# A change to a kernel

A Trainium2 kernel in Tile. Each change is traced through the code before it is run; then its result is given, and at the end why.

## The inputs

From the reference program:

~~~python
D_MODEL = 1024
BATCH = 1
SEQ = 1024
DEPTH = 1
GRID_W = 64
CTX_LEN = 256
D_BRANCH = D_MODEL // 2
NA_HEAD_DIM = 64
NA_HEADS = D_BRANCH // NA_HEAD_DIM
WIN_ROWS = 8
WIN_COLS = 16
Q_COLS = 16
BAND_COLS = min(Q_COLS + WIN_COLS, GRID_W)
SHORT_CONV_W = 3
CONF_CONV_W = 31
N_BRANCH = 3
EPS = 1e-6
NEG_INF = -1e30
A_Q = 0 * D_BRANCH
A_K = 1 * D_BRANCH
A_V = 2 * D_BRANCH
A_Z = 3 * D_BRANCH
B_B = 4 * D_BRANCH
B_C = 5 * D_BRANCH
B_V = 6 * D_BRANCH
B_Z = 7 * D_BRANCH
C_GLU = 8 * D_BRANCH
C_Z = 10 * D_BRANCH
GATES = 11 * D_BRANCH
D_IN = GATES + N_BRANCH * D_MODEL
kernel_name = 'hybrid_na_shortconv_conformer_dit'
_drawn_inputs = setup_inputs
def setup_inputs(seed: int = 0) -> dict:
    key = jax.random.key(seed)
    ks = jax.random.split(key, 20)
    def nrm(k, shape, scale):
        return jax.random.normal(k, shape, jnp.float32) * scale
    return {
        'x': nrm(ks[0], (BATCH, SEQ, D_MODEL), 1.0),
        'c': nrm(ks[1], (BATCH, D_MODEL), 1.0),
        'ctx': nrm(ks[2], (BATCH, CTX_LEN, D_MODEL), 1.0),
        'c_ctx': nrm(ks[3], (D_MODEL,), 1.0),
        'norm_g': 1.0 + nrm(ks[4], (DEPTH, D_MODEL), 0.05),
        'w_ada': nrm(ks[5], (DEPTH, D_MODEL, 3 * D_MODEL), D_MODEL ** -0.5),
        'b_ada': nrm(ks[6], (DEPTH, 3 * D_MODEL), 0.02),
        'w_in': nrm(ks[7], (DEPTH, D_MODEL, D_IN), D_MODEL ** -0.5),
        'q_norm_g': 1.0 + nrm(ks[8], (DEPTH, NA_HEAD_DIM), 0.05),
        'k_norm_g': 1.0 + nrm(ks[9], (DEPTH, NA_HEAD_DIM), 0.05),
        'rpb': nrm(ks[10], (DEPTH, NA_HEADS, 2 * WIN_ROWS - 1, 2 * WIN_COLS - 1), 0.1),
        'conv_short_w': nrm(ks[11], (DEPTH, SHORT_CONV_W, D_BRANCH), SHORT_CONV_W ** -0.5),
        'conv_conf_w': nrm(ks[12], (DEPTH, CONF_CONV_W, D_BRANCH), CONF_CONV_W ** -0.5),
        'conv_conf_b': nrm(ks[13], (DEPTH, D_BRANCH), 0.02),
        'ln_conf_g': 1.0 + nrm(ks[14], (DEPTH, D_BRANCH), 0.05),
        'ln_conf_b': nrm(ks[15], (DEPTH, D_BRANCH), 0.02),
        'w_out_a': nrm(ks[16], (DEPTH, D_BRANCH, D_MODEL), D_BRANCH ** -0.5),
        'w_out_b': nrm(ks[17], (DEPTH, D_BRANCH, D_MODEL), D_BRANCH ** -0.5),
        'w_out_c': nrm(ks[18], (DEPTH, D_BRANCH, D_MODEL), D_BRANCH ** -0.5),
        'w_o': nrm(ks[19], (DEPTH, D_MODEL, D_MODEL), D_MODEL ** -0.5),
    }
def setup_inputs(seed=0):
    import zlib
    import numpy as np
    out = dict(_drawn_inputs(seed))
    spreads = {}
    factors = {'ctx': 3.369,
     'q_norm_g': 8.0,
     'k_norm_g': 8.0,
     'rpb': 49.503,
     'conv_conf_b': 8.0,
     'ln_conf_g': 7.172,
     'ln_conf_b': 27.228}
    for name, (base, spread) in spreads.items():
        noise = np.random.default_rng([zlib.crc32(name.encode()), seed]).standard_normal(out[name].shape)
        drawn = base * np.exp(spread * noise) if base else spread * noise
        out[name] = __import__('jax').numpy.asarray(drawn.astype(out[name].dtype))
    for name, factor in factors.items():
        out[name] = (out[name] * factor).astype(out[name].dtype)
    return out
~~~

## The kernel

This version passes the check below. Parts that the changes do not touch are left out, as marked.

~~~python
from contextlib import ExitStack
import concourse.bass as bass
import concourse.tile as tile
from concourse import mybir
from concourse._compat import with_exitstack
from concourse.masks import make_identity
F32 = mybir.dt.float32
F32R = mybir.dt.float32r
BF16 = mybir.dt.bfloat16
AF = mybir.ActivationFunctionType
ALU = mybir.AluOpType
AX = mybir.AxisListType
PSUM = bass.MemoryType.PSUM
DRAM = bass.MemoryType.DRAM
P = 128
D = 1024
KT = 8
S = 1024
L = 256
EPS = 1e-6
HD = 64
IMG_W = 48
TYPE_OFF = (0, 288, 672)
MASK_N = 960
QB = 8
SPAN = 384
KINDS = ((TYPE_OFF[1], 3, 0, 0), (TYPE_OFF[0], 2, 0, SPAN), (TYPE_OFF[2] + 96, 2, 1, SPAN + 256))
FIRST_COL = (0, 8, 0)
BIAS_AT = (SPAN, 0, SPAN + 256)
SLOTS = 20
WARM = 4
BETWEEN = 2
NT = 2
ROWS = 15
LAG = 3
EARLY = 6
BEHIND = 4
RAW1 = 6
GATED = 7
CTX_AT = (8, 3, 3, 3)
@with_exitstack
def tile_hybrid(ctx: ExitStack, tc, x, xT, cx, cond, crow, ng, w_ada, b_ada, wqkv, wz,
# ... lines 43 to 45 left out
    cst = ctx.enter_context(tc.tile_pool(name="cst", bufs=1))
    hp_pool = ctx.enter_context(tc.tile_pool(name="hT", bufs=1, reuse_waits="tile"))
    edge = ctx.enter_context(tc.tile_pool(name="edge", bufs=1, side="right"))
    edge.tile([P, 32], F32, name="edge")
    rp = ctx.enter_context(tc.tile_pool(name="rp", bufs=6, side="right"))
    wctx = ExitStack()
    wp = wctx.enter_context(tc.tile_pool(name="w", bufs=9, side="right"))
    dram = ctx.enter_context(tc.tile_pool(name="dram", bufs=1, space=DRAM))
    mctx = ExitStack()
    ps_m = mctx.enter_context(tc.tile_pool(name="ps_m", bufs=2, space=PSUM))
    ps_q = mctx.enter_context(tc.tile_pool(name="ps_q", bufs=1, space=PSUM))
    small = cst.tile([P, 56], F32, name="pad0")
    ident = cst.tile([P, P], F32, name="ident")
    make_identity(nc, ident)
    half_neg = cst.tile([P, 8], F32, name="half_neg")
    pool.memset(half_neg, -0.5)
    def const(src, shape, name):
        t = cst.tile(shape, F32, name=name)
        nc.sync.dma_start(t, src)
        return t
    def rsqrt_mean(dst, ss, n, k):
        pool.tensor_scalar(out=dst, in0=ss, scalar1=1.0 / n, scalar2=EPS, op0=ALU.mult, op1=ALU.add)
        state["pow"] = pool.tensor_tensor(out=dst, in0=dst, in1=half_neg[:, :k], op=ALU.pow)
    def split_chunk(src, n, lo_eng, raw=None):
        wp = state["wp"]
        if raw is None:
            raw = wp.tile([P, 384], F32, tag="wr", name="wr", bufs=3)
            nc.sync.dma_start(raw[:, :n], src)
        hi = wp.tile([P, 384], F32R, tag="wh", name="wh")
        act.copy(hi[:, :n], raw[:, :n])
        lo = wp.tile([P, 384], F32R, tag="wl", name="wl")
        lo_eng.tensor_tensor(out=lo[:, :n], in0=raw[:, :n], in1=hi[:, :n].bitcast(F32), op=ALU.subtract)
        return hi, lo
    def load_w(src, kts, lo_eng):
        parts = []
        for k0 in range(0, kts, 3):
            n = min(3, kts - k0)
            hi, lo = split_chunk(src[:, k0 * P : (k0 + n) * P], n * P, lo_eng)
            for i in range(n):
                parts.append((hi[:, i * P : (i + 1) * P], lo[:, i * P : (i + 1) * P]))
        return parts
    def mm3(ps, terms):
        n = len(terms)
        for i, (ah, al, bh, bl) in enumerate(terms):
            pe.matmul(ps, ah, bh, start=i == 0, stop=False)
            pe.matmul(ps, ah, bl, start=False, stop=False)
            pe.matmul(ps, al, bh, start=False, stop=i == n - 1)
    def qkv_weights(hp):
        return [split_chunk(wqkv[hp, :, k * 384 : (k + 1) * 384], 384, (dve, pool)[k % 2]) for k in range(KT)]
    vd = [dram.tile([S, P], F32, name=f"vd{i}") for i in range(4)]
    yad = [dram.tile([P, S], F32, name=f"yad{i}") for i in range(4)]
    ud = [dram.tile([P, S], F32, name=f"ud{i}") for i in range(4)]
    zad = [dram.tile([P, S], F32, name=f"zad{i}") for i in range(4)]
    zbd = [dram.tile([P, S], F32, name=f"zbd{i}") for i in range(4)]
    ysd = [dram.tile([P, S], F32, name=f"ysd{i}") for i in range(4)]
    zcd = [dram.tile([P, S], F32, name=f"zcd{i}") for i in range(4)]
    cvd = [dram.tile([P, S], F32, name=f"cvd{i}") for i in range(4)]
    gd = [dram.tile([P, S], F32, name=f"gd{i}") for i in range(3 * KT)]
    td = [[dram.tile([P, 512], F32, name=f"td{i}{j}") for j in range(4)] for i in range(4)]
    ZA, BG, CG, BV, BZ, CA, CGL, CZ, GT = 0, 4, 8, 12, 16, 20, 24, 28, 32
    B512 = [slice(0, 512), slice(512, 1024)]
    p1d, c11d = {}, {}
    gate_no = [KT + k for k in range(KT)] + list(range(KT)) + [2 * KT + k for k in range(KT)]
    def pairs():
        g = iter(gate_no)
        two_gates = lambda: ("gate", next(g), next(g))
        for i in range(4):
            if i % 2 == 0:
                yield "bz", i, i + 1
            yield "b_start", i, None
            yield two_gates()
            yield "b_end", i, next(g)
        for i in range(4):
            yield ("cz", i, i + 1) if i % 2 == 0 else ("za", i - 1, i)
            yield two_gates()
# ... lines 121 to 124 left out
    def lead(n):
        kind, i, _ = plan[n]
        return {"bz": BZ, "b_start": CG, "gate": GT, "b_end": BG, "cz": CZ, "za": ZA}[kind] + i
    state = {"wp": wp}
    qg8 = cst.tile([P, 1], F32, name="qg8")
    kgn = cst.tile([P, 1], F32, name="kgn")
    def qkv(hp, w=None, cts=None, first=(), mid=None):
        w = w or qkv_weights(hp)
        qT = a1.tile([P, QB, P], F32, tag="qT", name="qT")
        kT = a1.tile([P, 8, P], F32, tag="kT", name="kT")
        kcT = a1.tile([P, L], F32, tag="kcT", name="kcT")
        tms = []
        def image(ts):
            for t in ts:
# ... lines 139 to 141 left out
                else:
                    ps = ps_m.tile([P, 512], F32, tag="m", name="ps")
                    mm3(ps[:, :384], [(hcols(0, k, sl), hcols(1, k, sl), w[k][0], w[k][1]) for k in range(KT)])
                tm = a1.tile([P, 256], F32, tag="tm", name="tm", bufs=5)
                raw = a1.tile([P, 384], F32, tag="raw", name="raw", bufs=3)
# ... lines 147 to 150 left out
                if t % 4 == 3:
                    hf = t // 4
                    ps = ps_q.tile([P, 512], F32, tag="q", name="psq")
# ... lines 154 to 157 left out
                    ps = ps_q.tile([P, 512], F32, tag="q", name="psk")
# ... lines 159 to 163 left out
        def values():
            vb = a1.tile([P, 8, P], F32, tag="vb", name="vb")
            vsrc = vd[hp].rearrange("(r j c) d -> j r c d", r=16, j=8, c=8)
            for j in range(8):
                state["vb"] = nc.sync.dma_start(vb[:, j, :], vsrc[j])
            return vb
        def context():
            if not state["vc"]:
                a1.tile([P, 2 * L], F32R, tag="cht", name="cht", bufs=4)
            state["vc"] = 1
            vc = [a1.tile([P, 2, P], F32R, tag=f"vc{h}", name="vc") for h in range(2)]
            pc = [ps_m.tile([P, 512], F32, tag="m", name="psc"), ps_q.tile([P, 512], F32, tag="q", name="psc")]
            for k in range(KT):
                if cts:
                    cht = cts[k // 2][:, k % 2]
                else:
                    cht = a1.tile([P, 2 * L], F32R, tag="cht", name="cht", bufs=4)
# ... lines 181 to 188 left out
            pst_ = ps_q.tile([P, 512], F32, tag="q", name="pskc")
            raws = []
            for t in range(2):
                tm = a1.tile([P, 256], F32, tag="tm", name="tmc", bufs=5)
                raw = a1.tile([P, 384], F32, tag="raw", name="rawc", bufs=3)
# ... lines 194 to 217 left out
        state[hp] = (qT, kT, kcT, vb, vc)
    def norm(ps, dst, n):
        sq = a1.tile([P, 256], F32, tag="sqh", name="sqh", bufs=1)
        state["sq"] = act.activation(sq[:, : n * HD], ps, AF.Square)
        ss = cst.tile([P, 4], F32, tag="ssh", name="ssh", bufs=3)
        state["red"] = dve.tensor_reduce(out=ss[:, :n], in_=sq[:, : n * HD].rearrange("p (h d) -> p h d", d=HD), axis=AX.X, op=ALU.add)
        rsqrt_mean(ss[:, :n], ss[:, :n], HD, n)
        dve.tensor_tensor(out=dst.rearrange("p (h d) -> p h d", d=HD), in0=ps.rearrange("p (h d) -> p h d", d=HD),
                          in1=ss[:, :n].rearrange("p (h o) -> p h o", o=1).broadcast_to([P, n, HD]), op=ALU.mult)
    hlf = [[hp_pool.tile([P, 2, 512], F32R, name=f"ha{k}") for k in range(KT)]]
    def hcols(part, k, sl):
        o = sl.start // 512
        return hlf[o][k][:, part, sl.start - o * 512 : sl.stop - o * 512]
    chd = dram.tile([KT, P, 2 * L], F32, name="chd")
    def tmp(name="tmp"):
        return rp.tile([P, 512], F32, tag="tmp", name=name)
    mkd = dram.tile([2, P, MASK_N], F32, name="mkd")
    rpd = dram.tile([8, HD, 16, IMG_W], F32, name="rpd")
    def eight_columns():
        nc.sync.dma_start(mkd.rearrange("w (h c) n -> h w (c n)", c=8), mask.rearrange("h (r w c) n -> (h r) w (c n)", w=2, c=8))
        nc.sync.dma_start(rpd.rearrange("a (r c) k m -> (a r) (c k m)", c=8),
                          rpbs.rearrange("a (r w c) k m -> w (a r) (c k m)", w=2, c=8)[0])
    a1ctx = ExitStack()
    a1 = a1ctx.enter_context(tc.tile_pool(name="a1", bufs=1))
    AB = cst.tile([P, 2, KT, 2], F32, name="AB")
    state["vc"] = 0
    def glu(i):
        for _ in glu_steps(i, lambda src: load_w(src, KT, pool), lambda name: ps_m.tile([P, 512], F32, tag="m", name=name)):
            pass
# ... lines 247 to 262 left out
    with tc.tile_pool(name="st", bufs=1) as st, tc.tile_pool(name="ps_t", bufs=1, space=PSUM) as pst:
        zr = rp.tile([P, 512], F32R, tag="tmp", name="zr")
        dve.tensor_copy(zr, half_neg[:, 0:1].broadcast_to([P, 512]))
        warm = pst.tile([P, 512], F32, tag="t", name="warm", bufs=NT)
        for i in range(WARM):
            pe.matmul(warm, zr[:, :P], zr, start=True, stop=True)
        def row4k(name, dt=F32):
            return st.tile([P, D], dt, tag="row", name=name, bufs=ROWS)
        def four(t):
            return t.rearrange("p (a b n) -> p a b n", a=2, b=2)
        def two(t):
            return t.rearrange("p (a n) -> p a n", a=2)
        cond_t = const(cond, [P, KT, 2], "cond_t")
        ab = cst.tile([P, 2, KT, 2], F32, name="ab")
        act.activation(cond_t, cond_t, AF.Silu)
        def silu_rows(i, banks=None):
            r = st.tile([P, D], F32, name=("sc", "sc1")[i])
            for h in range(2):
                ps = banks[h] if banks else pst.tile([P, 512], F32, tag="t", name="c_ps", bufs=NT)
                for k in range(4):
                    state["c_ps"] = pe.transpose(out=ps[:, k * P : k * P + P], in_=cond_t[:, 4 * h + k, i : i + 1].broadcast_to([P, P]), identity=ident)
                with tc.issue_after(state["sq0"].ins) if i else ExitStack():
                    if i or h:
                        act.copy(r[:, B512[h]], ps)
                    else:
                        dve.tensor_copy(r[:, B512[h]], ps)
            return four(r)
        def load_w_ada(k, js=(0, 1)):
            ws = []
            for j in js:
                w = four(hp_pool.tile([P, D], F32, tag=f"hb{7 - 2 * k - j}", name="wada") if 2 * k + j < EARLY else row4k("wada"))
                nc.sync.dma_start(w, four(w_ada[1 - j, k]))
                ws.append(w)
            return ws
        def load_x(src, t, x_):
            nc.sync.dma_start(x_, four(src[t * P : (t + 1) * P, :]))
            return x_
        def normed(xt, eng=dve, behind=None):
            sq = st.tile([P, 2, 2, 256], BF16, tag="sq", name="sq")
            n = state["x"] = state.get("x", -1) + 1
            ss, rs = small[:, n : n + 1], small[:, 10 + n : 11 + n]
            state["xsq"] = act.activation(sq, xt, AF.Square, accum_out=ss)
            rsqrt_mean(rs, ss, D, 1)
            with tc.issue_after(state[behind].ins) if behind else ExitStack():
                if eng is act:
                    state["xs"] = act.activation(xt, xt, AF.Identity, scale=rs)
                else:
                    eng.tensor_scalar(out=xt, in0=xt, scalar1=rs, scalar2=None, op0=ALU.mult)
            return xt
        def modulated(k, tiles, i, hi, lo, on=act, sub=dve):
            n = len(tiles) * P
            pt = pst.tile([P, 512], F32, tag="t", name="xT_ps", bufs=NT)
            for j, xt in enumerate(tiles):
                ins = pe.transpose(out=pt[:, j * P : (j + 1) * P], in_=xt[:, k // 4, k % 4 // 2, k % 2 * P : k % 2 * P + P], identity=ident)
                if k == 0 and tiles is x0:
                    with tc.issue_after(ins.ins):
                        busy(BETWEEN)
            a, b = AB[:, i, k, 0:1], AB[:, i, k, 1:2]
            act.activation(hi, pt[:, :n], AF.Identity, bias=b, scale=a)
            xh = st.tile([P, 512], F32, tag="xh", name="xh", bufs=3)
            if on is act:
                ins = act.activation(xh[:, :n], pt[:, :n], AF.Identity, bias=b, scale=a)
                if n == 512:
                    state["xh"] = ins
            else:
                dve.tensor_scalar(out=xh[:, :n], in0=pt[:, :n], scalar1=a, scalar2=b, op0=ALU.mult, op1=ALU.add)
            sub.tensor_tensor(out=lo, in0=xh[:, :n], in1=hi.bitcast(F32), op=ALU.subtract)
        sc = silu_rows(0)
# ... lines 331 to 337 left out
        x0 = [load_x(x, t, four(a1.tile([P, D], F32, tag=("qT", "kT", "vb")[t], name="xt")) if t < 3 else four(row4k("xt"))) for t in range(4)]
        wa[0] += load_w_ada(0, (1,))
        first = [ps_m.tile([P, 512], F32, tag="m", name="ps") for t in range(2)]
        first += [pst.tile([P, 512], F32, tag="k", name="ps", bufs=3) for t in range(3)]
        first.append(ps_q.tile([P, 512], F32, tag="q", name="ps"))
        dx = small[:, 36:52].rearrange("p (k j) -> p k j", j=2)
        w0 = []
        def image_ada(k):
            junk = st.tile([P, 2, 2, 256], BF16, tag="junk", name="junk", bufs=1)
            for j in range(2):
                d, t = small[:, 20 + 2 * k + j : 21 + 2 * k + j], AB[:, 0, k, j : j + 1]
                state["ada"] = dve.scalar_tensor_tensor(out=junk, in0=wa[k][j], scalar=1.0, in1=sc, op0=ALU.mult, op1=ALU.mult, accum_out=d)
                state[f"ada{j}"] = dve.tensor_scalar(out=t, in0=d, scalar1=ab[:, 0, k, j : j + 1], scalar2=None if j else ab[:, 1, k, 0:1],
                                  op0=ALU.add, **({} if j else {"op1": ALU.mult}))
        def ctx_ada(i):
            k, j = i // 2, i % 2
            if i < EARLY:
                w = four(row4k("wada"))
                nc.sync.dma_start(w, four(w_ada[1 - j, k]))
            else:
                w = wa[k][j]
            junk = st.tile([P, 2, 2, 256], BF16, tag="junk", name="junk", bufs=1)
            dve.scalar_tensor_tensor(out=junk, in0=w, scalar=1.0, in1=scx, op0=ALU.mult, op1=ALU.mult, accum_out=dx[:, k, j : j + 1])
        def busy(n):
            for _ in range(n):
                pe.matmul(first[0], zr[:, :P], zr, start=True, stop=True)
        with tc.issue_after(state["c_ps"].ins):
            busy(2 * WARM)
        image_ada(0)
        for n, xt in enumerate(x0):
            normed(xt, behind=f"ada{n // 3}")
        state["sq0"] = state["xsq"]
        with tc.issue_after(state["c_ps"].ins):
            scx = silu_rows(1, first[4:])
        x1 = []
        def outer(k, ts):
            for t in ts:
                o, sl = first[t][:, :384], slice(t * P, t * P + P)
                pe.matmul(o, hcols(0, k, sl), w0[k][0], start=k == 0, stop=False)
                pe.matmul(o, hcols(0, k, sl), w0[k][1], start=False, stop=False)
                pe.matmul(o, hcols(1, k, sl), w0[k][0], start=False, stop=k == KT - 1)
        gated = []
        def load_rows(src, quarters=None):
            if quarters:
                hi, lo = ([t[:, i] for t in quarters[2 * n : 2 * n + 2] for i in range(2)] for n in range(2))
            else:
                hi, lo = ([t[:, o : o + 256] for o in range(0, D, 256)] for t in (row4k("ghi", F32R), row4k("glo", F32R)))
            for o in range(4):
                raw = wp.tile([P, 384], F32, tag="wr", name="wr", bufs=3)
                state["rows"] = nc.sync.dma_start(raw[:, :256], src[:, o * 256 : o * 256 + 256])
                with tc.issue_after(state["xs"].ins):
                    act.copy(hi[o], raw[:, :256])
                dve.tensor_tensor(out=lo[o], in0=raw[:, :256], in1=hi[o].bitcast(F32), op=ALU.subtract)
            return [(hi[k // 2][:, k % 2 * P : k % 2 * P + P], lo[k // 2][:, k % 2 * P : k % 2 * P + P]) for k in range(KT)]
        hlf.append([])
        def second(k):
            hlf[1].append(hp_pool.tile([P, 2, 512], F32R, tag=f"hb{k}", name=f"hb{k}"))
            modulated(k, x1, 0, hcols(0, k, slice(512, 768)), hcols(1, k, slice(512, 768)))
            outer(k, (4, 5))
        for k in range(KT):
            raw = tmp("wraw")[:, :384]
            nc.sync.dma_start(raw, wqkv[0, :, k * 384 : k * 384 + 384])
            if k:
                wa.append(load_w_ada(k))
                image_ada(k)
            w0.append([wp.tile([P, 384], F32R, tag=t, name=t) for t in ("wh", "wl")])
            act.copy(w0[k][0], raw)
            with tc.issue_after(state["ada"].ins):
                dve.tensor_tensor(out=w0[k][1], in0=raw, in1=w0[k][0].bitcast(F32), op=ALU.subtract)
            modulated(k, x0, 0, hcols(0, k, B512[0]), hcols(1, k, B512[0]))
            outer(k, range(4))
            if k == 2:
                x1 += [normed(load_x(x, t, four(row4k("xt"))), act) for t in (4, 5)]
            if k >= LAG:
                second(k - LAG)
            if k == KT - 1:
                x2 = [normed(load_x(x, t, four(row4k("xt"))), act, "xh") for t in (6, 7)]
            if k == GATED:
                gated.append(load_rows(wz[CGL], [a1.tile([P, 2, 256], F32R, tag="cht", name="grow", bufs=4) for _ in range(4)]))
# ... lines 417 to 423 left out
        def rest_image():
            for k in range(KT):
                modulated(k, x2, 0, hcols(0, k, slice(768, S)), hcols(1, k, slice(768, S)), (act, dve)[k % 2])
        rest_image()
        with tc.issue_after(state["ada"].ins):
            for i in late:
                ctx_ada(i)
        xc = [normed(load_x(cx, t, four(row4k("xt"))), (dve, act)[t]) for t in range(2)]
        pool.tensor_tensor(out=dx, in0=dx, in1=ab[:, 0], op=ALU.add)
        pool.tensor_tensor(out=AB[:, 1], in0=dx, in1=ab[:, 1], op=ALU.mult)
        ch0 = []
        def context_h():
            for k in range(0, KT, 2):
                c = two(row4k("ch0", F32R))
                for i in range(2):
                    modulated(k + i, xc, 1, c[:, i, :L], c[:, i, L:], dve, pool)
                state["chd"] = nc.sync.dma_start(chd[k : k + 2].rearrange("k p n -> p k n"), c.bitcast(F32))
                ch0.append(c)
        def middle():
            g = glu_steps(0, lambda src: gated.pop() if gated else load_rows(src), lambda name: pst.tile([P, 512], F32, tag="k", name=name, bufs=3))
            for c in (0, 1, 0):
                context_h() if c else next(g, None)
            with tc.issue_after(state["rows"].ins):
                eight_columns()
        w1raw = []
        for k in range(0, RAW1, 2):
            r = row4k("w1raw")
            nc.sync.dma_start(r[:, :768], wqkv[1, :, k * 384 : k * 384 + 768])
            w1raw += [r[:, :384], r[:, 384:768]]
        qkv(0, w0, ch0, first, middle)
        w1 = [split_chunk(wqkv[1, :, k * 384 : k * 384 + 384], 384, (dve, pool)[k % 2], w1raw[k] if k < RAW1 else None)
              for k in range(KT)]
    with tc.tile_pool(name="at", bufs=1, reuse_waits="tile") as at, \
            tc.tile_pool(name="ps_s", bufs=1, space=PSUM) as ps_s, \
            tc.tile_pool(name="ps_p", bufs=2, space=PSUM) as ps_p:
        mk = at.tile([P, 768], BF16, name="mk")
# ... lines 460 to 466 left out
        for h in range(2):
            t = at.tile([P, SPAN + 512], F32, name=f"bias{h}")
# ... lines 469 to 472 left out
        for h in range(2):
            t = at.tile([P, QB, P], F32R, name=f"qlz{h}")
# ... lines 475 to 477 left out
        phl = [at.tile([P, SLOTS, P], F32R, name=n) for n in ("phi", "plo")]
        def stacks(hp, h):
# ... lines 480 to 482 left out
            qd = at.tile([P, QB, P], F32R, tag=f"qd{h}", name="qd")
            ql = qlz[h]
            ks = at.tile([P, 8, P], F32R, tag=f"ks{h}", name="ks")
            kc = at.tile([P, L], F32R, tag=f"kc{h}", name="kc")
            vs = at.tile([P, 8, P], F32R, tag=f"vs{h}", name="vs")
# ... lines 488 to 497 left out
        def bias_of(head):
            t = biases[head % 2]
            for r0 in (0, 6):
                img = at.tile([P, 320], F32, tag="img", name="img", bufs=2)[:, : 6 * IMG_W].rearrange("p (r m) -> p r m", m=IMG_W)
# ... lines 502 to 513 left out
        def near(b):
            return max(0, b - 1), min(QB, b + 2)
        def scores(b0, qd, ql, ks, kc, bias):
            sc = ps_s.tile([P, 2, L], F32, tag="sc", name="sc")
            mn = cst.tile([P, 8], F32, tag="mn", name="mn", bufs=4)
# ... lines 519 to 523 left out
            for i in range(2):
# ... lines 525 to 528 left out
                sl = ps_s.tile([P, 512], F32, tag="sl", name="sl")
                pe.matmul(sl[:, :n], qd[:, b], ks[:, j0:j1], start=True, stop=False)
                pe.matmul(sl[:, :n], ql[:, b], ks[:, j0:j1], start=False, stop=True)
                pt = at.tile([P, SPAN + L], F32, tag="pt", name="pt", bufs=4)
# ... lines 533 to 543 left out
        def turned(srcs, hi, lo, dims):
            pp = ps_p.tile([P, 512], F32, tag="pp", name="pp")
            for c, src in enumerate(srcs):
                pe.transpose(out=pp[:, c * P : c * P + P], in_=src, identity=ident)
            v = pp[:, : len(srcs) * P].rearrange("p (c n) -> p c n", c=dims)
            act.copy(hi, v)
            dve.tensor_tensor(out=lo, in0=v, in1=hi.bitcast(F32), op=ALU.subtract)
        def attend(hp):
            ya = at.tile([P, 16, 64], F32, tag="ya", name="ya", bufs=1)
            for h in range(2):
                bias = bias_of(2 * hp + h)
                with tc.issue_after(state["exp"].ins) if hp == 0 and h else ExitStack():
                    qd, ql, ks, kc, vs, vc = stacks(hp, h)
                hs = slice(h * HD, h * HD + HD)
                os = slice(HD - h * HD, P - h * HD)
                for half in range(2):
                    q0, k0 = 4 * half, 3 * half
                    py = ps_s.tile([P, 512], F32, tag="py", name="py")
                    sent = []
                    def weigh(w, s0, s1, o, last=False):
                        for part in phl:
                            state["py"] = pe.matmul(py[:, o * P : (o + s1 - s0) * P], w, part[:, s0:s1].rearrange("p s n -> p (s n)"),
                                                    start=not sent, stop=last and part is phl[1], skip_group_check=True)
                            sent.append(1)
                    def keys(j):
                        a, b = max(q0, j - 1), min(q0 + 4, j + 2)
                        s0 = 2 * (j - k0) + a - q0
                        weigh(vs[:, j], s0, s0 + b - a, a - q0)
# ... lines 572 to 594 left out
        def quarter_bank():
            state["qb"] = state.get("qb", 0) + 1
            if state["qb"] % 3 == 0:
                return ps_q.tile([P, 512], F32, tag="q", name="qps")
            return ps_m.tile([P, 512], F32, tag="m", name="qps")
        def quarter_part(part, n, w, ps):
            for k in range(4 * part, 4 * part + 4):
                wh, wl = w[k]
                bh, bl = hcols(0, k, B512[0]), hcols(1, k, B512[0])
                pe.matmul(ps, wh, bh, start=k == 0, stop=False, skip_group_check=True)
                pe.matmul(ps, wh, bl, start=False, stop=False, skip_group_check=True)
                pe.matmul(ps, wl, bh, start=False, stop=k % 4 == 3, skip_group_check=True)
            kind, i, _ = plan[n]
            t = tmp("quarter")
            if part == 0:
                p1d[n] = dst = dram.tile([P, 512], F32, name=f"p1d{n}")
# ... lines 611 to 614 left out
            else:
                c11d[n] = dst = dram.tile([P, 512], F32, name=f"c11d{n}")
                act.copy(t, ps)
            nc.sync.dma_start(dst, t)
        def first_quarters(ns):
            begun = None
            for n in (*ns, None):
                new = None
                if n is not None:
                    new = n, load_w(wz[lead(n)], KT, pool), quarter_bank()
                    quarter_part(0, *new)
                if begun:
                    quarter_part(1, *begun)
                begun = new
        def h_sums(j):
            def whole(o, k):
                t = tmp("hsum")
                pool.tensor_tensor(out=t, in0=hlf[o][k][:, 0].bitcast(F32), in1=hlf[o][k][:, 1].bitcast(F32), op=ALU.add)
                return t
            def less(i, a, b):
                pool.tensor_tensor(out=b, in0=a, in1=b, op=ALU.subtract)
                nc.sync.dma_start(td[i][j], b)
            t1, b12 = whole(0, j), whole(1, j)
# ... lines 638 to 666 left out
    tp = ctx.enter_context(tc.tile_pool(name="tp", bufs=1, reuse_waits="tile"))
    sctx = ExitStack()
    sp = sctx.enter_context(tc.tile_pool(name="sp", bufs=1, reuse_waits="tile"))
# ... lines 670 to 673 left out
    def s512(name, tag="s", bufs=5, dt=F32):
        return sp.tile([P, 512], dt, tag=tag, name=name, bufs=bufs)
    def split(hi, lo, src, eng):
        act.copy(hi, src)
        eng.tensor_tensor(out=lo, in0=src, in1=hi.bitcast(F32), op=ALU.subtract)
    def sub(eng, dst, a, b):
        eng.tensor_tensor(out=dst, in0=a, in1=b, op=ALU.subtract)
    def pair(t):
        return t[:, 0], t[:, 1]
# ... lines 683 to 685 left out
    T = [[pair(tp.tile([P, 2, 512], F32R, tag=f"T{i}", name=f"T{i}", bufs=4)) for j in range(4)] for i in (1, 2, 3)]
    T4 = [pair(hlf[1][j]) for j in range(4)]
    def load_t(blocks, i):
        for j in range(4):
            hi, lo = blocks[j]
            nc.sync.dma_start(lo.bitcast(F32), td[i][j])
            split(hi, lo, lo.bitcast(F32), dve)
# ... lines 693 to 695 left out
    for ct in (BZ, BZ + 1):
        r = sp.tile([P, S], F32, tag="y", name="wry", bufs=2)
# ... lines 698 to 700 left out
    pool.tensor_tensor(out=early_s[0], in0=early[2], in1=early[3], op=ALU.add)
    sub(pool, early_s[1], early_s[0], early[0])
    ahead = []
    for src in (early[0], early_s[1]):
        ahead.append([s512(n, "hs", 4, F32R) for n in ("ah", "al")])
        split(*ahead[-1], src, dve)
    with tc.issue_after(state["py"].ins):
        first_quarters(ahead_of[-BEHIND:])
    mctx.close()
    wctx.close()
    gctx = ExitStack()
    wq = ctx.enter_context(tc.tile_pool(name="wq", bufs=1, side="right", reuse_waits="tile"))
    pctx = gctx
    ps_g = gctx.enter_context(tc.tile_pool(name="ps_g", bufs=5, space=PSUM, reuse_waits="tile"))
    ps_h = gctx.enter_context(tc.tile_pool(name="ps_h", bufs=1, space=PSUM, reuse_waits="tile"))
    ps_c = gctx.enter_context(tc.tile_pool(name="ps_c", bufs=1, space=PSUM, reuse_waits="tile"))
    def desk(name):
        return ps_h.tile([P, 512], F32, tag="h", name=name)
    def bank(name):
        return ps_g.tile([P, 512], F32, tag="g", name=name)
    def conv_steps():
        for i in range(4):
            u = sp.tile([P, 1056], F32, tag="upad", name="upad", bufs=2)
            pool.memset(u[:, 0:15], 0.0)
            pool.memset(u[:, 1039:1056], 0.0)
            nc.sync.dma_start(u[:, 15:1039], ud[i])
            acc = ps_c.tile([P, S], F32, tag="cv", name="cv")
            for j in range(31):
                src = u[:, j : j + S]
                if j == 0:
                    dve.tensor_scalar(out=acc, in0=src, scalar1=cf_t[:, i, 0:1], scalar2=None, op0=ALU.mult)
                else:
                    dve.scalar_tensor_tensor(out=acc, in0=src, scalar=cf_t[:, i, j : j + 1], in1=acc, op0=ALU.mult, op1=ALU.add)
                yield
            for b in range(2):
                y = ev("cvo")
                act.activation(y, acc[:, B512[b]], AF.Identity, bias=cfb_t[:, i : i + 1])
                nc.sync.dma_start(cvd[i][:, B512[b]], y)
    conv = conv_steps()
    def conv_step(n):
        for _ in range(n):
            next(conv, None)
    def wsplit(src, eng):
        hi = wq.tile([P, 512], F32R, tag="wh", name="wh", bufs=8)
        lo = wq.tile([P, 512], F32R, tag="wl", name="wl", bufs=8)
        split(hi, lo, src, eng)
        return hi, lo
    def product(ps, w, blocks, first, last):
        for j in range(4):
            ks = slice(j * P, j * P + P)
            wh, wl = w[0][:, ks], w[1][:, ks]
            bh, bl = blocks[j]
            pe.matmul(ps, wh, bh, start=first and j == 0, stop=False, skip_group_check=True)
            pe.matmul(ps, wh, bl, start=False, stop=False, skip_group_check=True)
            pe.matmul(ps, wl, bh, start=False, stop=last and j == 3, skip_group_check=True)
    def add(ps, t, name):
        o = tmp(name)
        dve.tensor_tensor(out=o, in0=ps, in1=t, op=ALU.add)
        return o
    def ev(name):
        return sp.tile([P, 512], F32, tag="ev", name=name, bufs=4)
    def raw_rows():
        state["wr"] = state.get("wr", 0) + 1
        if state["wr"] % 4 == 0:
            return sp.tile([P, D], F32, tag="wrs", name="wrs")
        return wq.tile([P, D], F32, tag="wr", name="wr", bufs=3)
# ... lines 767 to 824 left out
    def of(kind, name, dt=F32R):
        tag = homes[kind][turn[kind] % len(homes[kind])]
        turn[kind] += 1
        if tag[0] == "T":
            return tp.tile([P, S], dt, tag=tag, name=name, bufs=4)
        return hp_pool.tile([P, S], dt, tag=tag, name=name)
    def loaded_y(i, name):
        hi, lo = of("yb", name), of("yb", name)
        nc.sync.dma_start(lo.bitcast(F32), ysd[i])
        for b in range(2):
            split(hi[:, B512[b]], lo[:, B512[b]], lo[:, B512[b]].bitcast(F32), dve)
        return hi, lo
    def a_load(i):
        hi, lo = (of(("ya1", "ya0")[i // 2], "ya") for _ in range(2))
        nc.sync.dma_start(hi.bitcast(F32), yad[i])
        nc.sync.dma_start(lo.bitcast(F32), zad[i])
        return hi, lo
    def a_result(hi, lo):
        for b in range(2):
            sl = B512[b]
            t = tmp("yz")
            pool.tensor_tensor(out=t, in0=hi[:, sl].bitcast(F32), in1=lo[:, sl].bitcast(F32), op=ALU.mult)
            split(hi[:, sl], lo[:, sl], t, pool)
            yield
    yb_s, cv, wnext = [], [], {}
    def w_raw(br, dm):
        r = wq.tile([P, D], F32, tag="wr", name="wro", bufs=3)
        for n in range(2):
            nc.sync.dma_start(r[:, B512[n]], wout[br, dm + n])
        for n in range(2):
            wnext[br, dm + n] = r[:, B512[n]]
    def cut(w):
        return [(w[0][:, k * P : k * P + P], w[1][:, k * P : k * P + P]) for k in range(w[0].shape[-1] // P)]
    def w_merge(br, dm):
        if (br, dm) not in wnext:
            w_raw(br, dm)
        w = wnext[br, dm]
        if not isinstance(w, list):
            w = cut(wsplit(w, dve if dm % 2 else pool))
            wnext[br, dm] = w
        return w
    def last_two(cts, uses):
        raw, sums = [], []
        for n, (ct0, ct1) in enumerate(cts):
            r = []
            for ct in (ct0, ct1):
                t = sp.tile([P, S], F32, tag="y", name="wry", bufs=2) if n else wq.tile([P, D], F32, tag="wr", name="wr", bufs=3)
# ... lines 872 to 875 left out
        def s_(n, a, b, op, name):
            t = s512(name)
            pool.tensor_tensor(out=t, in0=a, in1=b, op=op)
            return t
# ... lines 880 to 925 left out
    def run(*args, **kw):
        g = group(*args, **kw)
        next(g)
        if open_:
            next(open_.pop(), None)
        next(g)
        open_.append(g)
    def gate_out(i):
        def use(b, t):
            o = tmp("gate") if b == 0 else t
            act.activation(o, t, AF.Tanh, scale=0.5)
            nc.sync.dma_start(gd[i][:, B512[b]], o)
        return use
    def silu_out(dst):
        def use(b, t):
            o = tmp("silu")
            act.activation(o, t, AF.Silu)
            nc.sync.dma_start(dst[:, B512[b]], o)
        return use
    def b_start(n, i):
        u = sp.tile([P, 1026], F32, tag="bu", name="bu", bufs=1)
# ... lines 947 to 949 left out
        def meet(b, t):
            if b == 0 and b not in held and n not in c11d:
                c = tmp("c11")
                act.copy(c, t)
                t = c
            if b in held:
                pool.tensor_tensor(out=u[:, 1 + b * 512 : 513 + b * 512], in0=held[b], in1=t, op=ALU.mult)
            held[b] = t
        run(CG + i, BV + i, meet, meet, n=ahead_n(n))
        return u
    def ahead_n(n):
        return n if n in p1d else None
    def b_end(n, i, g, u):
        y = sp.tile([P, S], F32, tag="y", name="by", bufs=2)
        act.activation(y, u[:, 0:S], AF.Identity, scale=cs_t[:, i, 0:1])
        for j in (1, 2):
            dve.scalar_tensor_tensor(out=y, in0=u[:, j : j + S], scalar=cs_t[:, i, j : j + 1], in1=y, op0=ALU.mult, op1=ALU.add)
        def last(b, t):
            z = ev("zb")
            nc.sync.dma_start(z, zbd[i][:, B512[b]])
            (pool if b or n in c11d else dve).tensor_tensor(out=z, in0=t, in1=z, op=ALU.mult)
            pool.tensor_tensor(out=z, in0=z, in1=y[:, B512[b]], op=ALU.mult)
            nc.sync.dma_start(ysd[i][:, B512[b]], z)
        run(BG + i, GT + g, last, gate_out(g), n=ahead_n(n))
# ... lines 974 to 988 left out
    rest = last_gates
# ... lines 990 to 993 left out
    bp = ctx.enter_context(tc.tile_pool(name="bp", bufs=1, reuse_waits="tile"))
    ps_x = ctx.enter_context(tc.tile_pool(name="ps_x", bufs=6, space=PSUM, reuse_waits="tile"))
    ps_l = ctx.enter_context(tc.tile_pool(name="ps_l", bufs=2, space=PSUM, reuse_waits="tile"))
    def big(name, n=S, dt=F32):
        return bp.tile([P, n], dt, tag="big", name=name, bufs=8)
    lng_t = const(lng, [P, 4], "lng_t")
    lnb_t = const(lnb, [P, 4], "lnb_t")
    ones = bp.tile([P, P], F32, name="ones")
    onesr = bp.tile([P, P], F32R, name="onesr")
    pool.memset(ones, 1.0)
    act.copy(onesr, ones)
    def loaded(src, name, t=None):
        t = big(name) if t is None else t
        nc.sync.dma_start(t, src)
        return t
    mt = [None] * KT
    M11, M21, M22, MT1, MT2, MT3, MT4, t4 = ([None] * 4 for _ in range(8))
    def halves(t):
        return t[:, :512], t[:, 512:]
    def part(blocks, j, kind, src):
        blocks[j] = halves(of(kind, "mb"))
        split(*blocks[j], src, dve)
    def merge(br, ys, beside=lambda dm, b: None):
        for dm in range(KT):
# ... lines 1018 to 1021 left out
            for b in range(2):
                sl = B512[b]
                ps = ps_x.tile([P, 512], F32, tag="x", name="ops") if dm or br != 1 else ps_l.tile([P, 512], F32, tag="l", name="ops")
# ... lines 1025 to 1034 left out
    def blocks(dm, b, ps):
# ... lines 1036 to 1049 left out
        else:
            M22[j] = halves(hp_pool.tile([P, S], F32R, tag=f"ha{dm}", name="mb"))
# ... lines 1052 to 1059 left out
    gate = cst.tile([P, KT], F32, name="gate")
    def ltmp(name):
        return bp.tile([P, 512], F32, tag="ltmp", name=name, bufs=2)
    def col_sums(src_fn, res):
        for b in range(2):
            ps = ps_l.tile([P, 512], F32, tag="l", name="sums")
            ready = []
            def total(i, hi, lo):
                pe.matmul(ps, onesr, hi, start=i == 0, stop=False)
                pe.matmul(ps, onesr, lo, start=False, stop=i == 3)
            for i in range(4):
                s = src_fn(i, b)
                hi = bp.tile([P, 512], F32R, tag="lnh", name="lnh", bufs=3)
                lo = bp.tile([P, 512], F32R, tag="lnl", name="lnl", bufs=3)
# ... lines 1074 to 1080 left out
    def square(i, b):
        t = ltmp("sq")
        act.activation(t, cv[i][:, B512[b]], AF.Square)
        return t
    def norm_steps():
# ... lines 1086 to 1114 left out
        for b in range(2):
            ps = ps_l.tile([P, 512], F32, tag="l", name="rstd")
# ... lines 1117 to 1131 left out
    def gate_steps():
        cr = big("cr")
        nc.sync.dma_start(cr, crow[0:1, :].broadcast_to([P, D]))
        crs = big("crs")
        act.activation(crs, cr, AF.Silu)
        for k in range(KT):
            gw = big("gw")
            nc.sync.dma_start(gw, w_ada[2, k])
            yield
            dve.tensor_tensor_reduce(gw, gw, crs, 1.0, 0.0, ALU.mult, ALU.add, gate[:, k : k + 1])
        dve.tensor_tensor(out=gate, in0=gate, in1=b_t[:, 16:24], op=ALU.add)
        dve.tensor_scalar(out=gate, in0=gate, scalar1=0.5, scalar2=None, op0=ALU.mult)
# ... lines 1144 to 1146 left out
    def a_steps():
        for i in range(4):
            yield from a_result(*a_parts[i])
            ya_s.append(a_parts[i])
    asteps = a_steps()
    def beside_b(dm, b):
        if dm < 2:
            a_parts.append(a_load(2 * dm + b))
        else:
            next(asteps, None)
        for _ in range(3 if dm > 1 else 0):
            next(steps, None)
        if dm > 2 or dm + b == 3:
            next(gsteps, None)
    def beside_a(dm, b):
        for _ in range(2):
            next(steps, None)
# ... lines 1164 to 1170 left out
    def m_splits(j):
        with tc.issue_after(state["fin"].ins):
            t2, t3 = halves(mt[j])
            for blk, src in ((MT2, t2), (MT3, t3), (MT4, t4[j])):
                blk[j] = halves(hp_pool.tile([P, S], F32R, tag=f"ha{j}", name="mb") if blk is MT4 else of("yb", "mb"))
                ps = ps_l.tile([P, 512], F32, tag="l", name="copy")
                act.copy(ps, src)
                split(*blk[j], ps, dve)
    def fin_bank(name):
        return ps_x.tile([P, 512], F32, tag="x", name=name)
    def w_sum(name, a, b, op):
        state["ws"] = state.get("ws", 0) + 1
        t = bp.tile([P, 512], F32, tag=("lnh", "lnl")[state["ws"] % 2], name=name, bufs=3)
        pool.tensor_tensor(out=t, in0=a, in1=b, op=op)
        return t
    def w_rows(n):
        out_ = []
        for i in range(2):
            r = wq.tile([P, D], F32, tag="wr", name="wrf", bufs=3)
            nc.sync.dma_start(r, wo[2 * n + i])
            out_ += halves(r)
        return out_
    def put(dm, b, ps, base):
        o = tmp("o")
        dve.scalar_tensor_tensor(out=o, in0=ps, scalar=gate[:, dm : dm + 1], in1=base, op0=ALU.mult, op1=ALU.add)
        nc.sync.dma_start(out[dm, :, B512[b]], o)
# ... lines 1197 to 1216 left out
        x0, x1 = big("xr"), big("xr")
# ... lines 1218 to 1222 left out
        def corner():
            e = fin_bank("fe")
            product(e, wsplit(s4, dve), M22, True, True)
            return e
# ... lines 1227 to 1272 left out
def arrays(i):
# ... lines 1274 to 1281 left out
    return {
# ... lines 1283 to 1295 left out
        "qg": c(np.tile(a["q_norm_g"][0], 2).reshape(P, 1)),
        "kg": c(np.tile(a["k_norm_g"][0], 2).reshape(P, 1)),
# ... lines 1298 to 1305 left out
def build(ins):
    import concourse.bacc as bacc
    nc = bacc.Bacc("TRN2", target_bir_lowering=False, num_devices=1, dynamic_dma_scratch_size=1024)
    aps = {n: nc.dram_tensor(f"in_{n}", v.shape, F32, kind="ExternalInput").ap() for n, v in ins.items()}
    out = nc.dram_tensor("out_0", (KT, P, S), F32, kind="ExternalOutput").ap()
    with tile.TileContext(nc, schedule_with_timeline_sim=True) as tc:
        tile_hybrid(tc, **aps, out=out)
    return nc
def kernel(**inputs):
    from concourse.bass_utils import run_bass_kernel_spmd
    import numpy as np
    ins = arrays(inputs)
    nc = build(ins)
    r = run_bass_kernel_spmd(nc, [{f"in_{n}": v for n, v in ins.items()}], core_ids=[0])
    return np.ascontiguousarray(r.results[0]["out_0"].reshape(D, S).T).reshape(1, S, D)
~~~

## The check

Each version is built for the chip and then run in the instruction-level simulator with its race detector on. The run must end, and the outputs must be finite and agree with the reference within bounds. A version can fail by a data race, a semaphore race, a deadlock, NaN or inf, wrong values, a read of memory that it has not written, or a refusal by the build. The simulator fills memory that was never written with NaN and refuses most reads of bytes that still belong to an earlier tile. Tile gives a tile its slot at its first write; tiles of one tag take their slots in the order in which the code first writes them, while other ready work may be reordered; a deadlock over slots is found when the kernel is built.

## Change 1, to the kernel above

~~~diff
--- before.py
+++ after.py
@@ -309,7 +309,7 @@
                 else:
                     eng.tensor_scalar(out=xt, in0=xt, scalar1=rs, scalar2=None, op0=ALU.mult)
             return xt
-        def modulated(k, tiles, i, hi, lo, on=act, sub=dve):
+        def modulated(k, tiles, i, hi, lo, on=act, sub=dve, later=False):
             n = len(tiles) * P
             pt = pst.tile([P, 512], F32, tag="t", name="xT_ps", bufs=NT)
             for j, xt in enumerate(tiles):
@@ -326,7 +326,11 @@
                     state["xh"] = ins
             else:
                 dve.tensor_scalar(out=xh[:, :n], in0=pt[:, :n], scalar1=a, scalar2=b, op0=ALU.mult, op1=ALU.add)
-            sub.tensor_tensor(out=lo, in0=xh[:, :n], in1=hi.bitcast(F32), op=ALU.subtract)
+            def rest():
+                sub.tensor_tensor(out=lo, in0=xh[:, :n], in1=hi.bitcast(F32), op=ALU.subtract)
+            if later:
+                return rest
+            rest()
         sc = silu_rows(0)
         ng_t = const(ng, [P, KT], "ng_t")
         b_t = const(b_ada, [P, 24], "b_t")
@@ -342,13 +346,16 @@
         first.append(ps_q.tile([P, 512], F32, tag="q", name="ps"))
         dx = small[:, 36:52].rearrange("p (k j) -> p k j", j=2)
         w0 = []
-        def image_ada(k):
+        def image_ada(k, between=None):
             junk = st.tile([P, 2, 2, 256], BF16, tag="junk", name="junk", bufs=1)
             for j in range(2):
                 d, t = small[:, 20 + 2 * k + j : 21 + 2 * k + j], AB[:, 0, k, j : j + 1]
                 state["ada"] = dve.scalar_tensor_tensor(out=junk, in0=wa[k][j], scalar=1.0, in1=sc, op0=ALU.mult, op1=ALU.mult, accum_out=d)
                 state[f"ada{j}"] = dve.tensor_scalar(out=t, in0=d, scalar1=ab[:, 0, k, j : j + 1], scalar2=None if j else ab[:, 1, k, 0:1],
-                                  op0=ALU.add, **({} if j else {"op1": ALU.mult}))
+                                                      op0=ALU.add, **({} if j else {"op1": ALU.mult}))
+                if between and j == 0:
+                    with tc.issue_after(state["ada0"].ins):
+                        between()
         def ctx_ada(i):
             k, j = i // 2, i % 2
             if i < EARLY:
@@ -394,24 +401,28 @@
             hlf[1].append(hp_pool.tile([P, 2, 512], F32R, tag=f"hb{k}", name=f"hb{k}"))
             modulated(k, x1, 0, hcols(0, k, slice(512, 768)), hcols(1, k, slice(512, 768)))
             outer(k, (4, 5))
+        lows = []
         for k in range(KT):
             raw = tmp("wraw")[:, :384]
             nc.sync.dma_start(raw, wqkv[0, :, k * 384 : k * 384 + 384])
             if k:
                 wa.append(load_w_ada(k))
-                image_ada(k)
+                image_ada(k, lows.pop())
             w0.append([wp.tile([P, 384], F32R, tag=t, name=t) for t in ("wh", "wl")])
             act.copy(w0[k][0], raw)
             with tc.issue_after(state["ada"].ins):
                 dve.tensor_tensor(out=w0[k][1], in0=raw, in1=w0[k][0].bitcast(F32), op=ALU.subtract)
-            modulated(k, x0, 0, hcols(0, k, B512[0]), hcols(1, k, B512[0]))
+            lows.append(modulated(k, x0, 0, hcols(0, k, B512[0]), hcols(1, k, B512[0]), later=True))
+            if k == KT - 1:
+                lows.pop()()
             outer(k, range(4))
             if k == 2:
                 x1 += [normed(load_x(x, t, four(row4k("xt"))), act) for t in (4, 5)]
             if k >= LAG:
                 second(k - LAG)
             if k == KT - 1:
-                x2 = [normed(load_x(x, t, four(row4k("xt"))), act, "xh") for t in (6, 7)]
+                with tc.issue_after(state["xh"].ins):
+                    x2 = [normed(load_x(x, t, four(row4k("xt"))), act) for t in (6, 7)]
             if k == GATED:
                 gated.append(load_rows(wz[CGL], [a1.tile([P, 2, 256], F32R, tag="cht", name="grow", bufs=4) for _ in range(4)]))
         for k in range(KT - LAG, KT):
@@ -594,6 +605,8 @@
             nc.sync.dma_start(yad[hp], ya.rearrange("p r c -> p (r c)"))
         def quarter_bank():
             state["qb"] = state.get("qb", 0) + 1
+            if "ps_e" in state and state["qb"] % 2:
+                return state["ps_e"].tile([P, 512], F32, tag="e", name="qps", bufs=2)
             if state["qb"] % 3 == 0:
                 return ps_q.tile([P, 512], F32, tag="q", name="qps")
             return ps_m.tile([P, 512], F32, tag="m", name="qps")
@@ -731,11 +744,13 @@
                     dve.tensor_scalar(out=acc, in0=src, scalar1=cf_t[:, i, 0:1], scalar2=None, op0=ALU.mult)
                 else:
                     dve.scalar_tensor_tensor(out=acc, in0=src, scalar=cf_t[:, i, j : j + 1], in1=acc, op0=ALU.mult, op1=ALU.add)
-                yield
+                if j < 30:
+                    yield
             for b in range(2):
                 y = ev("cvo")
                 act.activation(y, acc[:, B512[b]], AF.Identity, bias=cfb_t[:, i : i + 1])
                 nc.sync.dma_start(cvd[i][:, B512[b]], y)
+            yield
     conv = conv_steps()
     def conv_step(n):
         for _ in range(n):
~~~

### Trace

1. The diff, hunk by hunk.
 - `modulated` gains `later`. The subtraction that writes `lo` moves into a closure `rest`, which is returned uncalled when `later` is true. It touches tag "xh" (3 slots) and the `ha`/`hb` tiles.
 - `image_ada` gains `between`, called after the j == 0 pair under `tc.issue_after(state["ada0"].ins)`.
 - The k loop gains a list `lows`. The closure is pushed after `modulated`, popped by the next trip's `image_ada`, and called at once for k == 7. `outer(k, range(4))` stays where it was.
 - `x2` is now wholly under `issue_after(state["xh"].ins)`, with no `behind`.
 - `quarter_bank` gains a branch on `"ps_e" in state`.
 - `conv_steps` yields for j < 30 and once more after the evacuation.

2. The closure's captured values. `rest` holds `sub`, `lo`, `xh`, `n` and `hi`, all locals of one call of `modulated`, so each closure keeps its own tiles. For x0, n = 4 * 128 = 512. `lo` is `hcols(1, k, B512[0])`, that is `hlf[0][k][:, 1, 0:512]`. The operands keep their kinds: fp32 `xh` and `hi.bitcast(F32)` in SBUF, fp32r output in SBUF, on the vector engine. Nothing about legality changes.

3. Do three "xh" slots suffice when the read of `xh` is put off? Trip 3 takes one slot for x0, then `second(0)` takes one for x1 and reads it at once. Trip 4's `image_ada` then reads trip 3's slot before trip 4's `modulated` takes another. At most two are live between a write and its read, so three slots hold and the delay creates no slot cycle.

4. Does `lows` ever pop empty? In trip 0, `if k:` is false and nothing is popped; one closure is pushed. Trips 1 to 6 pop one and push one. Trip 7 pops trip 6's, pushes its own, and `lows.pop()()` empties the list. `image_ada(0)` before the loop has `between` None. Each closure runs exactly once, so the Python side is sound.

5. Who writes `hcols(1, k, ...)` before `outer` reads it? Trip 0 is traced in the order the code emits it:
 - `raw` is loaded, `w0[0][0]` is copied, and `w0[0][1]` is subtracted.
 - `modulated(0, x0, ...)` does four transposes. `act.activation(hi, ...)` then writes `ha0[:, 0, 0:512]`, and a second activation writes `xh`. The closure is returned and `ha0[:, 1, 0:512]` is not written.
 - `if k == KT - 1` is false.
 - `outer(0, range(4))` follows. For t = 0, `sl` is 0:128 and the third product is `pe.matmul(o, hcols(1, 0, sl), w0[0][0], start=False, stop=k == KT - 1)`. Its stationary operand is `ha0[:, 1, 0:128]`. t = 1, 2, 3 read columns 128:512 of the same half.
 - Trip 1 then reaches `image_ada(1, lows.pop())`, and only there is the subtraction into `ha0[:, 1, 0:512]` emitted.

6. Could dependency tracking turn this round? Dependencies are taken from the order in which instructions are traced. At the trace of the matmul, no earlier write of `ha0[:, 1]` exists, so it gets no wait on the subtraction. The later subtraction is a write after a read and must wait for the matmuls. The order is thus fixed the wrong way: the read comes first on every schedule.

7. Might those bytes hold something valid from earlier? `ha0` comes from `hp_pool` with its own default tag `ha0`. The printed earlier writes into `hp_pool` go to tags `hb{7 - 2 * k - j}` through `load_w_ada`, not to `ha`. The pool is opened near the start with `cst` as the only printed SBUF pool before it. The printed statements up to trip 0 give no write of `ha0[:, 1]`. Lines 331 to 337 are left out, but in the earlier version the subtraction supplied this half, and nothing printed supplies it now. The tile has its slot through the write of `hi`, so its low half is simply unwritten memory.

8. The middle and last trips. Trip 3 reads `ha3[:, 1]` in `outer(3, range(4))`, while its writer comes in trip 4, the same fault. In trip 7 the closure is called before `outer(7, range(4))`, so only k = 7 is right. Seven of eight k values read an unwritten half. `second(k)` calls `modulated` without `later`, so `outer(k, (4, 5))` reads halves already written.

9. What follows from the read? The Trainium skill's PSUM page says a matmul without `first_mm` adds where the bit is set. The accumulation group of `first[0]` to `first[3]` would therefore take in whatever that half holds. The banks feed q, k and v of head pair 0. The fault is met at the matmul, long before an output.

10. Does `between` form a cycle? `issue_after(ada0)` adds an edge only to the vector engine's subtraction, whose other predecessors are trip k-1's activations and matmuls. Those matmuls do not wait on trip k's `ada0`. No cycle is visible.

11. The `x2` hunk. `state["xh"]` was last set by trip 7's x0 call, with `on is act` and n == 512. The ACT squares and scalings come after it, while their loads are on another queue. The edge points back to an instruction already traced. This closes.

12. `quarter_bank`. No printed line stores `state["ps_e"]`; the key test then keeps the old path, and some lines are left out. Nothing turns on it.

13. `conv_steps`. Before, there were 31 yields per i, with the evacuation after the 31st. Now there are 30 plus one after the evacuation, again 31. The last evacuation comes one call sooner, and `acc` is complete at j = 30 before it is read. Harmless.

14. Weighing. Slots, list handling, edges and the generator all hold. The one certain fault is step 5: `outer(0, range(4))` is traced before the deferred write of `ha0[:, 1]`, and nothing can reorder them. The forecast is a read of never-written memory at the first trip's third product.

Verdict before the run: it reads memory that it has not written, or goes out of bounds (chance of passing: 3 in 100).

### Result

The version read memory that it had not written, or went out of bounds.

~~~text
RuntimeError: Attempt to read data for sbuf tensor ha0_161 (id: 11) accessed memory that's uninitialized
~~~

## Trying a fix

Step 5 of the trace found this fault. The message's ha0_161 is the tile ha0 from hlf[0][0]: outer(0, range(4)) reads its part 1, 512 columns, before rest is called in trip 1. The same slip stands at k = 1 to 6, so each product must follow its own closure.

~~~diff
--- before.py
+++ after.py
@@ -409,4 +409,5 @@
                 wa.append(load_w_ada(k))
                 image_ada(k, lows.pop())
+                outer(k - 1, range(4))
             w0.append([wp.tile([P, 384], F32R, tag=t, name=t) for t in ("wh", "wl")])
             act.copy(w0[k][0], raw)
@@ -416,5 +417,5 @@
             if k == KT - 1:
                 lows.pop()()
-            outer(k, range(4))
+                outer(k, range(4))
             if k == 2:
                 x1 += [normed(load_x(x, t, four(row4k("xt"))), act) for t in (4, 5)]
~~~

Every low half now has its write traced before outer reads it. Trips 1 to 7 issue k = 0 to 6, and trip 7 also issues k = 7, so eight calls keep start and stop in order. The late reads hold wh and wl longer, but 8 of 9 slots are used. Three xh slots still suffice, and no edge points forward. The left-out lines and the altered tensor engine order remain a modest risk. Chance of passing: 88 in 100.

The patched version passed the check.

The pass confirms that the deferred writes now come before their reads; no chip run was made. The patch cures the fault and keeps the closures. It gives up tracing each trip's two high-part products before the next trip's `image_ada`; only the third product had to move. The forecast says "The late reads hold wh and wl longer", but `qkv(0, w0, ch0, first, middle)` takes `w0` later still. The other hunks were not tested alone.

## Why change 1 failed

The deciding rule, that a read waits only for writes traced before it, comes from the code and Tile's tracking of dependencies. Before the change, `modulated` itself issued the subtraction into `lo`, so every product in `outer` had a writer to wait for. By the code a chip would multiply leftover SBUF bytes into the first head pair's sums, so it would be harmed (not run).

The trace in hindsight. The forecast of the failing run was right. Step 5 decided it by tracing trip 0, and step 6 showed that scheduling cannot restore the order; both hold. Step 7 rested partly on left-out lines for the absence of an earlier writer of `ha0[:, 1]`; the message settles that. Step 12 also rested on left-out lines for `ps_e`. The patched version leaves the changes of steps 10 to 13 in place, so its pass in the simulator supports them there together, though it settles nothing about the chip.

To carry over. When a write is put off through a closure, list every read of its bytes traced between the old place and the new call, and check that each one that needs the new value is traced after the call.
